# A change to a kernel

A Trainium2 kernel in Tile. Each change is traced through the code before it is run; then its result is given, and at the end why.

## The inputs

From the reference program:

~~~python
D_MODEL = 2048
BATCH = 1
SEQ = 256
DEPTH = 1
HEAD_DIM = 128
GDN_HEADS = 8
MOBA_HEADS = 8
GDN_WIDTH = GDN_HEADS * HEAD_DIM
MOBA_WIDTH = MOBA_HEADS * HEAD_DIM
MIX_WIDTH = GDN_WIDTH + MOBA_WIDTH
CONV_WIDTH = 4
GDN_CHUNK = 64
MOBA_BLOCK = 256
MOBA_TOPK = 3
MOBA_Q_CHUNK = 32
N_GROUPS = 4
EXPERTS_PER_GROUP = 8
N_EXPERTS = N_GROUPS * EXPERTS_PER_GROUP
TOPK_IN_GROUP = 2
D_EXPERT = 512
EXPERT_ROW_BLOCK = 128
RMS_EPS = 1e-6
NEG_INF = -1e30
IN_SPLITS = (GDN_WIDTH, GDN_WIDTH, GDN_WIDTH, GDN_WIDTH, GDN_HEADS, GDN_HEADS, MOBA_WIDTH, MOBA_WIDTH, MOBA_WIDTH)
IN_PROJ_WIDTH = 4 * GDN_WIDTH + 2 * GDN_HEADS + 3 * MOBA_WIDTH
kernel_name = 'hybrid_gdn_moba_hier_moe_block'
_drawn_inputs = setup_inputs
def setup_inputs(seed: int = 0) -> dict:
    key = jax.random.key(seed)
    ks = jax.random.split(key, 20)
    f32 = jnp.float32
    def nrm(k, shape, scale):
        return jax.random.normal(k, shape, f32) * scale
    x = nrm(ks[0], (BATCH, SEQ, D_MODEL), 1.0)
    norm_mix_w = 1.0 + nrm(ks[1], (DEPTH, D_MODEL), 0.02)
    w_in = nrm(ks[2], (DEPTH, D_MODEL, IN_PROJ_WIDTH), D_MODEL ** -0.5)
    gdn_conv_w = nrm(ks[3], (DEPTH, CONV_WIDTH, 3 * GDN_WIDTH), CONV_WIDTH ** -0.5)
    gdn_A_log = jnp.log(jax.random.uniform(ks[4], (DEPTH, GDN_HEADS), f32, 1.0, 16.0))
    dt = jnp.exp(jax.random.uniform(ks[5], (DEPTH, GDN_HEADS), f32, float(np.log(1e-3)), float(np.log(1e-1))))
    gdn_dt_bias = dt + jnp.log(-jnp.expm1(-dt))
    gdn_out_norm_w = 1.0 + nrm(ks[6], (DEPTH, HEAD_DIM), 0.02)
    moba_out_norm_w = 1.0 + nrm(ks[7], (DEPTH, HEAD_DIM), 0.02)
    w_out = nrm(ks[8], (DEPTH, MIX_WIDTH, D_MODEL), MIX_WIDTH ** -0.5)
    norm_ffn_w = 1.0 + nrm(ks[9], (DEPTH, D_MODEL), 0.02)
    w_router_group = nrm(ks[10], (DEPTH, D_MODEL, N_GROUPS), D_MODEL ** -0.5)
    b_router_group = nrm(ks[11], (DEPTH, N_GROUPS), 0.01)
    w_router_expert = nrm(ks[12], (DEPTH, D_MODEL, N_EXPERTS), D_MODEL ** -0.5)
    b_router_expert = nrm(ks[13], (DEPTH, N_EXPERTS), 0.01)
    w_expert_gate = nrm(ks[14], (DEPTH, N_EXPERTS, D_MODEL, D_EXPERT), D_MODEL ** -0.5)
    w_expert_up = nrm(ks[15], (DEPTH, N_EXPERTS, D_MODEL, D_EXPERT), D_MODEL ** -0.5)
    w_expert_down = nrm(ks[16], (DEPTH, N_EXPERTS, D_EXPERT, D_MODEL), D_EXPERT ** -0.5)
    norm_final_w = 1.0 + nrm(ks[17], (D_MODEL,), 0.02)
    return {'x': x, 'norm_mix_w': norm_mix_w, 'w_in': w_in, 'gdn_conv_w': gdn_conv_w,
            'gdn_A_log': gdn_A_log, 'gdn_dt_bias': gdn_dt_bias, 'gdn_out_norm_w': gdn_out_norm_w,
            'moba_out_norm_w': moba_out_norm_w, 'w_out': w_out, 'norm_ffn_w': norm_ffn_w,
            'w_router_group': w_router_group, 'b_router_group': b_router_group,
            'w_router_expert': w_router_expert, 'b_router_expert': b_router_expert,
            'w_expert_gate': w_expert_gate, 'w_expert_up': w_expert_up,
            'w_expert_down': w_expert_down, 'norm_final_w': norm_final_w}
def setup_inputs(seed=0):
    import zlib
    import numpy as np
    out = dict(_drawn_inputs(seed))
    spreads = {}
    factors = {'gdn_out_norm_w': 3.711,
     'b_router_group': 23.316,
     'norm_final_w': 7.977,
     'moba_out_norm_w': 3.942,
     'norm_ffn_w': 2.849,
     'b_router_expert': 8.0}
    for name, (base, spread) in spreads.items():
        noise = np.random.default_rng([zlib.crc32(name.encode()), seed]).standard_normal(out[name].shape)
        drawn = base * np.exp(spread * noise) if base else spread * noise
        out[name] = jnp.asarray(drawn.astype(out[name].dtype))
    for name, factor in factors.items():
        out[name] = (out[name] * factor).astype(out[name].dtype)
    return out
~~~

## The kernel

This version passes the check below. Parts that the changes do not touch are left out, as marked.

~~~python
import itertools
from contextlib import ExitStack
import concourse.bass as bass
import concourse.tile as tile
from concourse import mybir
from concourse._compat import with_exitstack
F32 = mybir.dt.float32
F32R = mybir.dt.float32r
BF = mybir.dt.bfloat16
I32 = mybir.dt.int32
AF = mybir.ActivationFunctionType
OP = mybir.AluOpType
AX = mybir.AxisListType
PSUM = bass.MemoryType.PSUM
DRAM = bass.MemoryType.DRAM
D = 2048
T = 256
HD = 128
NK = D // 128
NE = 32
EB, NATB = 8, 3
FE = 512
SL = 64
EPS = 1e-6
BIG = 1e30
NX, NA = 2, 5
FIRST = "x" * NX + "a" * NA + "mrm"
ROUND = "x" * NX + "a" * NA + "mm"
NQ = NE // 4
PFI, PF0 = 3, 1
XA, XB = 2, 4
WARM = (10, 4, 4)
HT = 4
COLS = ((0, 512), (512, 512), (1024, 512), (1536, 256), (1792, 256))
OVG = 3
BS = 128 * 128 + 128
def bcast_rows(ap, offset, n, parts=128):
    return bass.AP(tensor=ap.tensor, offset=ap.offset + offset, ap=[[0, parts], [1, n]])
@with_exitstack
def tile_block(ctx, tc, x, norm_mix_w, w_in, conv_w, A_log, dt_bias, gonw, monw, w_out, nfw,
               w_rg, b_rg, w_re, b_re, w_g, w_u, w_d, nfinal, out, dbg=None):
    nc = tc.nc
    def dump(name, ap):
        if dbg is not None and name in dbg:
            nc.sync.dma_start(dbg[name], ap)
    pool = ctx.enter_context
    cst = pool(tc.tile_pool(name="cst", bufs=1))
    xp = pool(tc.tile_pool(name="xp", bufs=1))
    pp = pool(tc.tile_pool(name="pp", bufs=1, space=PSUM))
    drp = pool(tc.tile_pool(name="drp", bufs=1, space=DRAM))
    wxm = pool(tc.tile_pool(name="wxm", bufs=1, reuse_waits="tile"))
    rawp = pool(tc.tile_pool(name="rawp", bufs=1, reuse_waits="tile"))
    lstk = ExitStack()
    late = lstk.enter_context(tc.tile_pool(name="late", bufs=1))
    ring = lstk.enter_context(tc.tile_pool(name="ring", bufs=1))
    xtp = pool(tc.tile_pool(name="xtp", bufs=1, side="right", reuse_waits="tile"))
    pre = ExitStack()
    prc = pre.enter_context(tc.tile_pool(name="prc", bufs=1, side="right"))
    order = ExitStack()
    order.enter_context(tc.manual_schedule())
    def ps_proj(name):
        return pp.tile([128, 512], F32, name=name, tag="pj", bufs=4)
    def ps_tmp(name):
        return pp.tile([128, 512], F32, name=name, tag="pt", bufs=4)
    xs = xp.tile([128, 2, D], F32, name="xs")
    xv = x.rearrange("o (b p) d -> (o p) b d", p=128)
    def load_x(c0, n):
        for b in range(2):
            nc.sync.dma_start(xs[:, b, c0:c0 + n], xv[:, b, c0:c0 + n])
    rn = xp.tile([16, 128], F32, name="rn")
    nc.sync.dma_start(rn, norm_mix_w.rearrange("o (c p) -> (o c) p", p=128))
    load_x(0, 512)
    di = prc.tile([128, 128], I32, name="di")
    nc.gpsimd.iota(di, pattern=[[1, 128]], base=0, channel_multiplier=-1)
    ident = cst.tile([128, 128], F32, name="ident")
    nc.vector.tensor_scalar(ident, di, 0.0, None, op0=OP.is_equal)
    mhalf = cst.tile([128, 16], F32, name="mhalf")
    nc.vector.memset(mhalf, -0.5)
    ones1 = prc.tile([128, 1], F32, name="ones1")
# ... lines 80 to 82 left out
    nfe = cst.tile([128, 16], F32, name="nfe")
    colw = prc.tile([128, 114], F32, name="colw")
    nfr = prc.tile([128, 16], F32, name="nfr")
# ... lines 86 to 89 left out
    xhl = [[xtp.tile([128, NK // 2, T], F32R, name="xt" + c, tag="xw", bufs=2 * NX) for _ in range(2)] for c in "hl"]
    xh, xl = ([t[k // 8][:, k % 8] for k in range(NK)] for t in xhl)
    work = pre.enter_context(tc.tile_pool(name="work", bufs=1, side="right"))
    def wt(name, shape, tag=None, bufs=2, dt=F32):
        return work.tile(shape, dt, name=name, tag=tag or name, bufs=bufs)
    r0 = wt("r0", [128, 128], "E", EB)
    nc.gpsimd.dma_start(r0[0:96], conv_w.rearrange("o t (c p) -> (o t c) p", p=128))
    nc.gpsimd.dma_start(r0[96:97], gonw)
    nc.gpsimd.dma_start(r0[97:98], monw)
    r1 = wt("r1", [16, 128], "E", EB)
    nc.gpsimd.dma_start(r1, nfw.rearrange("o (c p) -> (o c) p", p=128))
    wba = wt("wba", [128, NK, 16], "E", EB)
    nc.gpsimd.dma_start(wba, w_in[0, :, 4096:4112].rearrange("(k p) c -> p k c", p=128))
    aexp = prc.tile([128, 8], F32, name="aexp")
    dtb = prc.tile([128, 8], F32, name="dtb")
    wr = late.tile([128, NK, 36], F32, name="wr")
    brow = cst.tile([128, 36], F32, name="brow")
    tile_of = lambda k: slice(k // 8 * 1024 + k % 8, k // 8 * 1024 + k % 8 + 1017, 8)
    def later_loads():
        nc.sync.dma_start(aexp, bcast_rows(A_log, 0, 8))
        nc.sync.dma_start(dtb, bcast_rows(dt_bias, 0, 8))
        yield
        nc.sync.dma_start(wr[:, :, 0:4], w_rg.rearrange("o (k p) n -> (o p) k n", p=128))
        yield
        nc.sync.dma_start(wr[:, :, 4:36], w_re.rearrange("o (k p) n -> (o p) k n", p=128))
        yield
        nc.sync.dma_start(nfe.rearrange("p (h k) -> p h k", k=8), nfw.rearrange("o (h p k) -> (o p) h k", p=128, k=8))
        nc.sync.dma_start(brow[:, 0:4], bcast_rows(b_rg, 0, 4))
        nc.sync.dma_start(brow[:, 4:36], bcast_rows(b_re, 0, 32))
        yield
    ss = prc.tile([128, 2, 4], F32, name="ss")
    rr = prc.tile([128, 2], F32, name="rr")
    R = prc.tile([128, T], F32, name="R")
    def norm_steps():
        for q in range(4):
            for b in range(2):
                sq = wt("sq", [128, 512], "nat", NATB)
                xq = xs[:, b, q * 512:(q + 1) * 512]
                if (q + b) % 2 == 0:
                    nc.scalar.activation(sq, xq, AF.Square, accum_out=ss[:, b, q:q + 1])
                else:
                    nc.vector.scalar_tensor_tensor(sq, xq, 1.0, xq, op0=OP.mult, op1=OP.mult, accum_out=ss[:, b, q:q + 1])
                yield
        nc.vector.reduce_sum(rr, ss, axis=AX.X)
        nc.vector.tensor_scalar(rr, rr, 1.0 / D, EPS, op0=OP.mult, op1=OP.add)
        nc.gpsimd.tensor_tensor(rr, rr, mhalf[:, 0:2], op=OP.pow)
        yield
        dg = wt("dg", [128, 3, 128], "E", EB)
# ... lines 138 to 140 left out
        for _ in range(3):
# ... lines 142 to 145 left out
    def x_step(k):
        pt = ps_tmp("px")
        for b in range(2):
            nc.tensor.transpose(pt[:, b * 128:(b + 1) * 128], xs[:, b, k * 128:(k + 1) * 128], ident)
        nc.scalar.activation(xh[k], pt[:, 0:256], AF.Copy, scale=nmc(k))
        nc.vector.scalar_tensor_tensor(xl[k], pt[:, 0:256], nmc(k), xh[k].bitcast(F32),
                                       op0=OP.mult, op1=OP.subtract)
    GK, GQ, GV, GZ, MQ, MK, MV = 1024, 0, 2048, 3072, 4112, 5136, 6160
# ... lines 154 to 158 left out
    RAWB, SPB = 4, 6
    def load(n):
        kind, hf = chunks[n // 16]
        src = w_out if kind == "wo" else w_in
        c0, k0 = base[kind] + hf * 512, n % 16
        t = rawp.tile([128, 2, 512], F32, name="w_raw", tag="raw", bufs=RAWB)
        if n in (4, 6, 8):
            load_x(256 * n - 512, 512)
        v = src[0, k0 * 128:(k0 + 2) * 128, c0:c0 + 512].rearrange("(k p) c -> p k c", p=128)
        for i in (0, 1) if n == 0 else [slice(0, 2)]:
            nc.sync.dma_start(t[:, i], v[:, i])
        raws[n], raws[n + 1] = t[:, 0], t[:, 1]
    def split(n):
        hi = ring.tile([128, 512], F32R, name="w_hi", tag="hi", bufs=SPB)
        nc.scalar.copy(hi, raws[n])
        lo = ring.tile([128, 512], F32R, name="w_lo", tag="lo", bufs=SPB)
        nc.vector.tensor_sub(lo, raws.pop(n), hi.bitcast(F32))
        splits[n] = (hi, lo)
    NT = 16 * len(chunks)
    ahead = [0, 0]
    def stream(n):
        while ahead[0] < min(NT, n + 2 * RAWB, 2 * n + 8):
            load(ahead[0])
            ahead[0] += 2
        while ahead[1] < min(NT, n + SPB - 1, 2 * n + 1):
            split(ahead[1])
            ahead[1] += 1
    def unit_T(pb, n):
        k = n % 16
        wh, wl = splits.pop(n)
        for c in range(4):
            o, cs = quarter(pb, c), slice(c * 128, (c + 1) * 128)
            nc.tensor.matmul(o, wh[:, cs], xh[k], start=(k == 0 and c % 2 == 0), stop=False, skip_group_check=True)
            nc.tensor.matmul(o, wh[:, cs], xl[k], start=False, stop=False, skip_group_check=True)
        for c in range(4):
            o, cs = quarter(pb, c), slice(c * 128, (c + 1) * 128)
            nc.tensor.matmul(o, wl[:, cs], xh[k], start=False, stop=(k == NK - 1), skip_group_check=True)
    def unit_N(pb, n, ah, al):
        k = n % 16
        wh, wl = splits.pop(n)
        for b in range(2):
            bs = slice(b * 128, (b + 1) * 128)
            nc.tensor.matmul(pb[b], ah[:, bs], wh, start=(k == 0), stop=False)
            nc.tensor.matmul(pb[b], al[:, bs], wh, start=False, stop=False)
        for b in range(2):
            nc.tensor.matmul(pb[b], ah[:, b * 128:(b + 1) * 128], wl, start=False, stop=(k == NK - 1))
    tasks = []
    clock = [0]
    def push(gen, delay=0, tail=False):
        tasks.append([clock[0] + delay, gen, tail])
    def tick(budget=3):
        clock[0] += 1
        for t in list(tasks):
            if not budget:
                break
            if t[0] <= clock[0]:
                budget -= 1
                try:
                    t[0] = clock[0] + (next(t[1]) or GAP)
                except StopIteration:
                    tasks.remove(t)
    GAP = 2
    tri_ = wt("tri", [128, 2, 128], "E", EB)
    tri_le, tri_gt = tri_[:, 0], tri_[:, 1]
    stri_bf = cst.tile([128, 128], BF, name="stri_bf")
    ones_bf = cst.tile([128, 128], BF, name="ones_bf")
    NEGD = prc.tile([128, 384], F32, name="NEGD")
    iot = cst.tile([128, SL], F32, name="iot")
    dsc = cst.tile([128, 32], F32, name="dsc")
    idc = prc.tile([128, 8, 32], F32, name="idc")
    dY = drp.tile([1, 8 * BS], F32, name="dY")
    wbs = wt("wbs", [128, NK, 32], "E", EB, F32R)
    beta = prc.tile([128, 2, 8], F32, name="beta")
    negG = prc.tile([128, 2, 8], F32, name="negG")
    suf = prc.tile([128, 8], F32, name="suf")
    drow = drp.tile([2, 8, 2, 128], F32, name="drow")
    pba = ps_tmp("pba")
    fold = prc.tile([32, 16], F32, name="fold")
    def more_consts():
        nc.gpsimd.iota(iot, pattern=[[1, SL]], base=1, channel_multiplier=0, allow_small_or_imprecise_dtypes=True)
# ... lines 239 to 265 left out
    def ba_step(k):
        nc.tensor.matmul(pba[0:32, 0:256], wbs[:, k, :], xh[k], start=(k == 0), stop=False, skip_group_check=True)
        nc.tensor.matmul(pba[0:16, 0:256], wbs[:, k, 0:16], xl[k], start=False, stop=(k == NK - 1),
                         skip_group_check=True)
    def decay_task():
# ... lines 271 to 306 left out
        gg = prc.tile([128, 2, 8], F32, name="gg")
# ... lines 308 to 314 left out
        rows = prc.tile([128, 2, 8, 2], F32, name="rows")
# ... lines 316 to 322 left out
        rsb = prc.tile([32, 128], F32, name="rsb")
# ... lines 324 to 327 left out
    E = {}
# ... lines 329 to 353 left out
    def quarter(pb, h):
        return pb[h // 2][:, (h % 2) * 256:(h % 2) * 256 + 256]
# ... lines 356 to 374 left out
    def qk_task(hf, la, pb):
        c0 = base["gk"] if la == 0 else base["gq"]
        sqs = []
        def dst(h):
            if la == 0:
                kq[4 * hf + h] = wt("kq", [128, 2, T], "kq", 5)
            return kq[4 * hf + h][:, la]
# ... lines 382 to 409 left out
        drk = drp.tile([16, 128], F32, name=f"drk{hf}")
        nc.sync.dma_start(drk, rks)
        yield
        RN = [wt("RN", [128, 2, T], "YY", 4) for _ in range(4)]
# ... lines 414 to 419 left out
        for h in range(4):
            H = 4 * hf + h
# ... lines 422 to 435 left out
    def side_step():
        if side:
            try:
                next(side[0])
            except StopIteration:
                side.pop(0)
    def inverse(hf):
        UB = wt("UB", [128, 32, 32], "nat", NATB)
        for g in range(4):
            nc.sync.dma_start(UB[32 * g:32 * g + 32], blocks(dU[hf], 0, 32))
        YB = wt("YB", [128, 8, 32], "YB", 1)
        nc.vector.tensor_copy(YB, idc)
        for _ in range(6):
# ... lines 449 to 460 left out
    def heads(hf):
        for h in range(4):
            y = wt("YY", [128, 2, 2, 128], "YY", 4)
            YY[4 * hf + h] = y
            nc.sync.dma_start(y[:, 1], square(dY, h))
            push(head_task(4 * hf + h), 5)
            yield 1
    dU = [drp.tile([1, 8 * BS], F32, name=f"dU{hf}") for hf in range(2)]
    def square(t, h):
        return bass.AP(tensor=t.tensor, offset=t.offset + 2 * h * BS, ap=[[128, 128], [BS, 2], [1, 128]])
    def blocks(t, off, rows):
        return bass.AP(tensor=t.tensor, offset=t.offset + off, ap=[[BS // 4, 32], [128, rows], [1, 32]])
    def v_task(hf, pb):
        vs = {}
        def dst(h):
            vs[h] = wt("vT", [128, T], "s2", 4)
            return vs[h]
        yield from conv_silu(pb, base["gv"] // 128 + 4 * hf, dst)
        yield 1
        for h in range(4):
            H = 4 * hf + h
# ... lines 482 to 488 left out
    def z_evac(hf, pb):
        z = wt("zs", [128, 2, 512], "nat", NATB)
        for b in range(2):
            nc.scalar.activation(z[:, b], pb[b], AF.Silu, scale=rr[:, b:b + 1])
        for h in range(4):
            zs[4 * hf + h] = z[:, :, h * 128:(h + 1) * 128]
    def out_head(og, h, wcol):
        pt = ps_tmp("pto")
        for b in range(2):
            nc.tensor.transpose(pt[:, b * 128:(b + 1) * 128], og[:, b], ident)
        mh, ml = mx["h", h // 8][:, h % 8], mx["l", h // 8][:, h % 8]
        nc.scalar.activation(mh, pt[:, 0:256], AF.Copy, scale=wcol)
        nc.vector.scalar_tensor_tensor(ml, pt[:, 0:256], wcol, mh.bitcast(F32),
                                       op0=OP.mult, op1=OP.subtract)
    done = [0]
    def head_task(H):
        e, y = E[H], YY[H]
        L0, A0, L1, A1 = e[:, 0:2], e[:, 2:4], e[:, 4], e[:, 5]
        U = [L0[:, 0], L1]
        nc.vector.transpose(y[:, 0].rearrange("p b t -> p (b t)"), y[:, 1].rearrange("p b t -> p (b t)"))
        ZT = wt("ZT", [128, 2, 64], "ZT", 4)
# ... lines 510 to 573 left out
    def mkq_task(hf, la, pb):
        for h in range(4):
            if la == 0:
                kq[8 + 4 * hf + h] = wt("mkq", [128, 2, T], "kq", 5)
            nc.vector.tensor_mul(kq[8 + 4 * hf + h][:, la], quarter(pb, h), R)
            if h % 2:
                yield 1
        if la:
            push(att_task(hf), 1)
    def att_task(hf):
        halves = ((0, slice(0, 128)), (1, slice(128, 384)))
        mxs = {}
        for h in range(6):
            if h < 4:
                H = 4 * hf + h
# ... lines 589 to 601 left out
            if 1 <= h < 5:
                H = 4 * hf + h - 1
# ... lines 604 to 608 left out
            if h >= 2:
                H = 4 * hf + h - 2
# ... lines 611 to 617 left out
    def mix_done(hf):
        half[hf] += 1
        if half[hf] == 2:
            push(pv_task(hf, 2 - hf), 2 - hf)
    def mv_evac(hf, pb):
        mvv[hf] = wt("mv", [128, 2, 512], "nat", NATB)
        for b in range(2):
            nc.scalar.activation(mvv[hf][:, b], pb[b], AF.Copy, scale=rr[:, b:b + 1])
    def pv_task(hf, gap):
        pos, ogs, sos = {}, {}, {}
        for h in range(8):
            if h < 4:
                H = 4 * hf + h
                v_ = mvv[hf][:, :, h * 128:(h + 1) * 128]
                P = PT[H][:, 1]
                po = ps_tmp("pmo")
                nc.tensor.matmul(po[:, 0:128], P[:, 0:128], v_[:, 0], start=True, stop=True, skip_group_check=True)
                nc.tensor.matmul(po[:, 128:256], P[:, 128:256], v_[:, 0], start=False, stop=False,
                                 skip_group_check=True)
                nc.tensor.matmul(po[:, 128:256], P[:, 256:384], v_[:, 1], start=False, stop=True,
                                 skip_group_check=True)
                og = wt("mog", [128, 2, 128], "og", 4)
# ... lines 640 to 645 left out
            if 1 <= h < 5:
                so = sos[h - 1]
                nc.vector.tensor_scalar(so, so, 1.0 / HD, EPS, op0=OP.mult, op1=OP.add)
                nc.gpsimd.tensor_tensor(so, so, mhalf[:, 0:2], op=OP.pow)
            if 2 <= h < 6:
                i = h - 2
# ... lines 652 to 659 left out
    def keep_warm(n):
        pw = ps_tmp("pw")
        for _ in range(n):
            nc.tensor.matmul(pw[:, 0:128], ident, ident, start=True, stop=True)
# ... lines 664 to 666 left out
    def column_steps():
        pc = ps_tmp("pc")
        nc.tensor.transpose(pc[:, 0:98], r0[:98], ident[:98, :98])
        nc.tensor.transpose(pc[:, 128:144], r1, ident[:16, :16])
        nc.vector.tensor_copy(colw[:, 0:98], pc[:, 0:98])
        nc.vector.tensor_copy(nfr, pc[:, 128:144])
        yield
        nc.scalar.copy(wbs[:, :, 0:16], wba)
        nc.vector.tensor_sub(wbs[:, :, 16:32], wba, wbs[:, :, 0:16].bitcast(F32))
        yield
    while ahead[0] < 8:
        load(ahead[0])
        ahead[0] += 2
# ... lines 680 to 687 left out
    for n in range(16 * 14):
        kind, hf = chunks[n // 16]
        k = n % 16
        if k == 0:
# ... lines 692 to 694 left out
        if n >= 4:
            next(norms, None)
        side_step()
        stream(n)
        if kind in ("gz", "mv"):
            unit_N(pb, n, xh[k], xl[k])
        else:
            unit_T(pb, n)
        if n >= 2:
            next(columns, None)
        if 6 <= n < NK + 6:
            ba_step(n - 6)
        if n >= 6:
            next(more_loads, None)
        if n == 0:
            for i in range(2):
                t = wxm.tile([128, 2, NK // 2, T], F32R, name="mhl", tag="wm", bufs=2)
                mx["h", i], mx["l", i] = t[:, 0], t[:, 1]
        if n >= 6:
            next(consts, None)
        side_step()
        tick()
        if n == NK + 6:
            push(decay_task())
        if k == 15:
            if kind == "gk":
                push(qk_task(hf, 0, pb))
            elif kind == "gq":
                push(qk_task(hf, 1, pb))
            elif kind == "gv":
                push(v_task(hf, pb))
            elif kind == "gz":
                z_evac(hf, pb)
            elif kind == "mk":
                push(mkq_task(hf, 0, pb), 8 if hf == 0 else 0)
            elif kind == "mq":
                push(mkq_task(hf, 1, pb))
            else:
                mv_evac(hf, pb)
                mix_done(hf)
    r2 = cst.tile([128, 2], F32, name="r2")
    s2p = cst.tile([128, 2, 4], F32, name="s2p")
    prt = ps_tmp("prt")
    prv = prt[:, 0:72].rearrange("p (b n) -> p b n", b=2)
    def transpose_x2(k, pt):
        for b in range(2):
            nc.tensor.transpose(pt[:, b * 128:(b + 1) * 128], xs[:, b, k * 128:(k + 1) * 128], ident)
        return pt
    def route(k, xt):
        for b in range(2):
            nc.tensor.matmul(prv[:, b], xt[:, b * 128:(b + 1) * 128], wr[:, k], start=(k == 0 and b == 0),
                             stop=(k == NK - 1), skip_group_check=True)
    def last_columns(pb):
# ... lines 748 to 751 left out
        xt = {k: ring.tile([128, 512], F32, name="xt4", tag="hi", bufs=SPB)[:, 0:256] for k in range(12, 16)}
        pt = {k: transpose_x2(k, (ps_proj if k % 2 else ps_tmp)("px2"))[:, 0:256] for k in range(12, 16)}
        sl = slice(1536, 2048)
        nc.scalar.activation(pb[0], xs[:, 0, sl], AF.Square, accum_out=s2p[:, 0, 3:4])
        for k in range(12, 16):
            if k % 2:
                nc.scalar.copy(xt[k], pt[k])
            else:
                nc.vector.tensor_copy(xt[k], pt[k])
            route(k, xt[k])
        nc.vector.scalar_tensor_tensor(pb[1], xs[:, 1, sl], 1.0, xs[:, 1, sl], op0=OP.mult, op1=OP.mult,
                                       accum_out=s2p[:, 1, 3:4])
    def residual(c, pb):
        n = 512
        for c0 in range(c * 512, (c + 1) * 512, n):
            for b in range(2):
                nc.vector.tensor_add(xs[:, b, c0:c0 + n], xs[:, b, c0:c0 + n], pb[b][:, c0 - c * 512:c0 - c * 512 + n])
        for b in range(2):
            nc.scalar.activation(pb[b], xs[:, b, c * 512:(c + 1) * 512], AF.Square, accum_out=s2p[:, b, c:c + 1])
    def router_task(c):
        xts = {}
        for k in range(4 * c, 4 * c + 6):
            if k < 4 * c + 4:
                pt = transpose_x2(k, ps_tmp("px2"))
                xts[k] = late.tile([128, T], F32, name="xt", bufs=3)
                if k % 2:
                    nc.scalar.copy(xts[k], pt[:, 0:256])
                else:
                    nc.vector.tensor_copy(xts[k], pt[:, 0:256])
            if k > 4 * c + 1:
                route(k - 2, xts[k - 2])
            yield 1
    wx, ready = {"x": []}, []
    kinds = itertools.chain(FIRST, itertools.cycle(ROUND))
    def raw_tiles(n):
        return [rawp.tile([128, 2, 512], F32, name="acc", tag="raw", bufs=RAWB) for _ in range(n)]
    def wslot(kind=None):
        kind = kind or next(kinds)
        if kind == "r":
            return raw_tiles(4)
        if kind == "x":
            if len(wx["x"]) < 2 * NX:
                ts = [xtp.tile([128, 2048], F32, name="wx", tag="xw", bufs=2 * NX) for _ in range(2)]
            else:
                ts = wx["x"][-2 * NX:][:2]
            wx["x"] += ts
        elif kind == "a":
            ts = [wx["a"].tile([128, 4096], F32, name="we", tag="we", bufs=NA)]
        else:
            ts = [wxm.tile([128, 4096], F32, name="wm", tag="wm", bufs=2)]
        return [t.rearrange("p (k c) -> p k c", c=512) for t in ts]
    def fetch(srcs):
        ks = [next(kinds) for _ in srcs]
        yield ks[0]
        a, b = [wslot(k) for k in ks]
        if len(a) == len(b) == 2:
            a, b = [a[0], b[0]], [a[1], b[1]]
        steps = [(i / len(ts), j, t, src[:, i * 8 // len(ts):(i + 1) * 8 // len(ts)])
                 for j, (ts, src) in enumerate(zip((a, b), srcs)) for i, t in enumerate(ts)]
        for i, (_, j, t, v) in enumerate(sorted(steps, key=lambda s: s[:2])):
            if i:
                yield ks[j]
            nc.sync.dma_start(t, v)
        yield [[ts[i * len(ts) // 8][:, i % (8 // len(ts))] for i in range(8)] for ts in (a, b)]
    def quad_loads(g):
        es = range(4 * g, 4 * g + 4)
        for half in range(2):
            for w in (w_g, w_u):
                for es2 in (es[:2], es[2:]):
                    yield from fetch([w[0, e, half * 1024:(half + 1) * 1024, :].rearrange("(p k) c -> p k c", k=8)
                                      for e in es2])
        for es2 in (es[:2], es[2:]):
            if g == NQ - 1 and es2 == es[2:]:
                for c0, n in COLS:
                    if c0 % 1024 == 0:
                        rooms = [wslot() for _ in es2]
                    out = []
                    for e, ts in zip(es2, rooms):
                        i = c0 // 512 % 2
                        t = ts[i] if len(ts) == 2 else ts[0][:, 4 * i:4 * i + 4]
                        v = t[:, :, c0 % 512:c0 % 512 + n]
                        nc.sync.dma_start(v, w_d[0, e, :, c0:c0 + n].rearrange("(f p) c -> p f c", p=128))
                        out.append([v[:, f] for f in range(4)])
                    yield out
                return
            for half in range(2):
                yield from fetch([w_d[0, e, half * 256:(half + 1) * 256, :]
                                  .rearrange("(p k) c -> p k c", k=2).rearrange("p k (i c) -> p (k i) c", c=512)
                                  for e in es2])
    loads = (t for g in range(NQ) for t in quad_loads(g))
    asked = [next(loads)]
    def load_step():
        t = next(loads)
        while not isinstance(t, str):
            ready.append(t)
            t = next(loads, "")
        asked[0] = t
    def weights():
        while not ready:
            load_step()
        return ready.pop(0)
    due = 0
    for n in range(16 * 14, NT):
        _, c = chunks[n // 16]
        if n % 16 == 0:
# ... lines 857 to 860 left out
        if n % 16 == 15:
            if c < 3:
                residual(c, pb)
                push(router_task(c), 2, True)
            else:
                while tasks:
                    tick(8)
                last_columns(pb)
        if "a" not in wx and all(t[2] for t in tasks):
            pre.close()
            wx["a"] = pool(tc.tile_pool(name="wxa", bufs=1, side="right", reuse_waits="tile"))
        else:
            may = {"x": n >= 16 * 14 + PF0, "a": "a" in wx, "m": n >= NT - 7, "r": False}
            if may[asked[0]] and n >= due:
                due = max(due, n - 4) + (PFI if asked[0] == "x" else 2 * PFI)
                load_step()
    dump("x2", xs)
    lstk.close()
    ep = pool(tc.tile_pool(name="ep", bufs=1, reuse_waits="tile"))
    st = lambda n, shape, dt=F32: ep.tile(shape, dt, name=n)
    def one_hots(g):
        oh = ep.tile([128, 2, 4, SL], F32R, name="oh", bufs=1)
        for b in range(2):
            nc.vector.tensor_tensor(oh[:, b], iot[:, None, :].to_broadcast([128, 4, SL]),
                                    slot[:, b, 4 * g:4 * g + 4, None].to_broadcast([128, 4, SL]), op=OP.is_equal)
        return oh
    def pieces(name, shape):
        return [ep.tile(shape, F32R, name=name + c, tag="part" + c, bufs=2) for c in "hl"]
    def parts(half, h, engine=nc.vector):
        src = xs[:, :, half * 1024:(half + 1) * 1024].rearrange("p b (i k) -> p b k i", k=8)[:, :, 2 * h:2 * h + 2]
        hi, lo = pieces("x", [128, 2, 2, 128])
        nc.scalar.copy(hi, src)
        engine.tensor_sub(lo, src, hi.bitcast(F32))
        return hi, lo
    def to_hidden(ph, k0):
        hT = ep.tile([128, 2, 4 * SL], F32, name="hT", bufs=HT)
        nc.vector.tensor_tensor(hT, ph.rearrange("p (k s) -> p k s", k=2),
                                nfe[:, k0:k0 + 2, None].to_broadcast([128, 2, 4 * SL]), op=OP.mult)
        return hT
    def gather(oh, half, h, xp=None):
        ph = ps_tmp("ph")
        hi, lo = xp or parts(half, h)
        for w in (hi, lo):
            for b in range(2):
                for i in range(2):
                    nc.tensor.matmul(ph[:, i * 256:(i + 1) * 256], w[:, b, i],
                                     oh[:, b].rearrange("p e s -> p (e s)"), start=(w is hi and i + b == 0),
                                     stop=(w is lo and b == 1), skip_group_check=True)
        return to_hidden(ph, 8 * half + 2 * h)
    def hidden(pgu, half, hT, h, pr, ws):
        for i in range(2):
            kk = 2 * h + i
            for j in range(2):
                c0 = (2 * pr + j) * SL
                nc.tensor.matmul(pgu[j * SL:(j + 1) * SL], hT[:, i, c0:c0 + SL], ws[j][kk],
                                 start=(half + kk == 0), stop=(half == 1 and kk == 7))
    def banks():
        return [[ps_proj("pgate"), ps_proj("pup")] for _ in range(2)]
    def first_part():
        oh, pgu = one_hots(0), banks()
        ws = weights()
        hTs = []
        for h in range(4):
            hTs.append(gather(oh, 0, h, first_parts.pop(0) if first_parts else None))
            hidden(pgu[0][0], 0, hTs[h], h, 0, ws)
        return oh, pgu, hTs
    while 2 * len(ready) < len(FIRST):
        load_step()
    first_parts = [parts(0, h, nc.gpsimd) for h in range(2)]
    nc.vector.reduce_sum(r2, s2p, axis=AX.X)
    nc.vector.tensor_scalar(r2, r2, 1.0 / D, EPS, op0=OP.mult, op1=OP.add)
    nc.gpsimd.tensor_tensor(r2, r2, mhalf[:, 0:2], op=OP.pow)
    lg = st("lg", [128, 2, 36])
    for b in range(2):
        nc.vector.scalar_tensor_tensor(lg[:, b], prv[:, b], r2[:, b:b + 1], brow, op0=OP.mult, op1=OP.add)
    dump("lg", lg)
    keep_warm(WARM[0])
    gl, el = lg[:, :, 0:4], lg[:, :, 4:36].rearrange("p b (g e) -> p b g e", e=8)
    G4, G1, E8, E1 = [128, 2, 4], [128, 2, 1], [128, 2, 4, 8], [128, 2, 4, 1]
    gm, ogr, gone = st("gm", G1), st("ogr", G4), st("gone", G1)
    m1, m2, o1, o2, eone, em = st("m1", E1), st("m2", E1), st("o1", E8), st("o2", E8), st("eone", E1), st("em", E8)
    def first_max(src, shape, mx, oh, one):
        idx = dsc[:, 32 - shape[-1]:32]
        idx = (idx[:, None, :] if len(shape) == 3 else idx[:, None, None, :]).to_broadcast(shape)
        nc.vector.reduce_max(mx, src, axis=AX.X)
        yield
        nc.vector.tensor_tensor(oh, src, mx.to_broadcast(shape), op=OP.is_equal)
        yield
        nc.vector.tensor_mul(oh, oh, idx)
        yield
        nc.vector.reduce_max(one, oh, axis=AX.X)
        yield
        nc.vector.tensor_tensor(oh, oh, one.to_broadcast(shape), op=OP.is_equal)
        yield
    groups = first_max(gl, G4, gm, ogr, gone)
    for _ in first_max(el, E8, m1, o1, eone):
        next(groups, None)
    nc.vector.scalar_tensor_tensor(em, o1, -BIG, el, op0=OP.mult, op1=OP.add)
    ogb = ogr[:, :, :, None].to_broadcast(E8)
# ... lines 960 to 962 left out
    def count(i, o):
        M = Mi[i]
        nc.vector.tensor_mul(M.rearrange("p b (g e) -> p b g e", e=8), o, ogb)
        nc.tensor.matmul(pq[:, 0:32], stri_bf, M[:, 0], start=(i == 0), stop=(i == 1), skip_group_check=True)
        nc.tensor.matmul(pq[:, 32:64], ones_bf, M[:, 0], start=False, stop=False, skip_group_check=True)
        nc.tensor.matmul(pq[:, 32:64], stri_bf, M[:, 1], start=False, stop=(i == 1), skip_group_check=True)
        for b in range(2):
            nc.tensor.matmul(pn[:, 0:32], ones_bf, M[:, b], start=(i == 0 and b == 0), stop=(i == 1 and b == 1))
    second = first_max(em, E8, m2, o2, eone)
    next(second)
    count(0, o1)
    keep_warm(WARM[1])
    for _ in second:
        pass
    count(1, o2)
    keep_warm(WARM[2])
    nc.vector.tensor_add(Mb, Mi[0], Mi[1])
    slot = st("slot", [128, 2, 32])
# ... lines 981 to 985 left out
    GM = GMr[:, :, 0:32]
# ... lines 987 to 1009 left out
    nc.vector.reduce_sum(nov, k8, axis=AX.X)
    novi = st("novi", [1, 1], I32)
    nc.vector.tensor_copy(novi, nov[0:1])
    nc.scalar.activation(t4, t4, AF.Silu)
    GO = st("GO", [128, 2, 32])
    nc.vector.scalar_tensor_tensor(GO, slot, SL + 0.5, GM, op0=OP.is_gt, op1=OP.mult)
    dump("GM", GM)
    dump("slot", slot)
    order.close()
    pool(tc.manual_schedule(engines={mybir.EngineType.SP}))
    def overflow():
        room = [wslot(k)[0][:, 0:4] for k in (next(kinds), next(kinds))]
        n = nc.values_load(novi, min_val=0, max_val=7)
        with tc.If(n > 0):
            with tc.For_i(0, n, 1):
                nc.vector.tensor_copy(iot, iot)
                cur = ep.tile([128, 1], F32, name="ov_cur")
                nc.vector.reduce_max(cur, key, axis=AX.X)
                oh = ep.tile([128, 32], F32, name="ov_oh")
                nc.vector.tensor_scalar(oh, key, cur, None, op0=OP.is_equal)
                go = ep.tile([128, 2], F32, name="ov_go")
                gs = ep.tile([128, 2, 32], F32, name="ov_gs")
                nc.vector.tensor_mul(gs, GO, oh[:, None, :].to_broadcast([128, 2, 32]))
                nc.vector.reduce_sum(go, gs, axis=AX.X)
                nc.vector.tensor_mul(oh, oh, key)
                nc.vector.tensor_sub(key, key, oh)
                ei = ep.tile([1, 1], I32, name="ov_ei")
                nc.vector.tensor_scalar(ei, cur[0:1], -1.0, 32.0, op0=OP.mult, op1=OP.add)
                e = nc.sync.value_load(ei, min_val=0, max_val=NE - 1)
                pgu = [[ps_proj(f"ovg{b}"), ps_proj(f"ovu{b}")] for b in range(2)]
                for q in range(4):
                    r0 = q // 2 * 1024
                    for i, w in enumerate((w_g, w_u)):
                        nc.sync.dma_start(room[i], w[0, bass.ds(e, 1), r0:r0 + 1024, :]
                                          .rearrange("o (p k) c -> (o p) k c", k=8)[:, q % 2 * 4:q % 2 * 4 + 4])
                    for h in range(2):
                        ph = ps_tmp("ph")
                        for kk in range(2):
                            for b in range(2):
                                nc.tensor.transpose(ph[:, kk * 256 + b * 128:kk * 256 + (b + 1) * 128],
                                                    xs[:, b, tile_of(4 * q + 2 * h + kk)], ident)
                        hT = to_hidden(ph, 4 * q + 2 * h)
                        for i in range(2):
                            for kk in range(2):
                                k = 2 * h + kk
                                for b in range(2):
                                    nc.tensor.matmul(pgu[b][i], hT[:, kk, b * 128:(b + 1) * 128], room[i][:, k],
                                                     start=(q + k == 0), stop=(q + k == 6))
                hgT = []
                for b in range(2):
                    hg = ep.tile([128, 512], F32, name="hg")
                    nc.scalar.activation(hg, pgu[b][0], AF.Silu, scale=r2[:, b:b + 1])
                    nc.vector.scalar_tensor_tensor(hg, pgu[b][1], r2[:, b:b + 1], hg, op0=OP.mult, op1=OP.mult)
                    pht = ps_tmp("pht")
                    for f in range(4):
                        nc.tensor.transpose(pht[:, f * 128:(f + 1) * 128], hg[:, f * 128:(f + 1) * 128], ident)
                    hgT.append(ep.tile([128, 4, 128], F32, name="hgT", bufs=2))
                    nc.scalar.copy(hgT[b].rearrange("p f s -> p (f s)"), pht)
                for c in range(4):
                    wt = room[c % 2]
                    nc.sync.dma_start(wt, w_d[0, bass.ds(e, 1), :, c * 512:(c + 1) * 512]
                                      .rearrange("o (f p) c -> (o p) f c", p=128))
                    for b in range(2):
                        py = ps_tmp("ovy")
                        for f in range(4):
                            nc.tensor.matmul(py, hgT[b][:, f], wt[:, f], start=(f == 0), stop=(f == 3))
                        nc.vector.scalar_tensor_tensor(acc(b, c * 512), py, go[:, b:b + 1], acc(b, c * 512),
                                                       op0=OP.mult, op1=OP.add)
    def acc(b, c0, n=512):
        return wx["acc"][2 * b + c0 // 1024][:, c0 // 512 % 2, c0 % 512:c0 % 512 + n]
    def quad(g, last):
        oh, pgu, hTs = start.pop()
        GT, sl = [], []
        for half in range(2):
            nxt = []
            for i in range(2):
                for pr in range(2):
                    if (g, half, i, pr) == (0, 0, 0, 0):
                        continue
                    ws = weights()
                    for h in range(4):
                        hidden(pgu[pr][i], half, hTs[h], h, pr, ws)
                        if i + pr == 2 and half == 0:
                            nxt.append(gather(oh, 1, h))
            hTs = nxt
            if half == 0:
                for pr in range(2):
                    pgt = ps_tmp("pgt")
                    ohp = [oh[:, b, 2 * pr:2 * pr + 2].rearrange("p e s -> p (e s)").bitcast(F32) for b in range(2)]
                    for b in range(2):
                        nc.tensor.matmul(pgt[:, 256:289], ohp[b], GMr[:, b], start=(b == 0), stop=(b == 1),
# ... lines 1101 to 1103 left out
                    GT.append(ep.tile([128, 2, 128], F32R, name="GT", bufs=2))
                    nc.scalar.copy(GT[pr].rearrange("p b t -> p (b t)"), pgt[:, 0:256])
                    sl.append(ep.tile([128, 2], F32, name="sl", bufs=4))
# ... lines 1107 to 1112 left out
        for pr in range(2):
            hg = ep.tile([128, 512], F32, name="hg")
            nc.scalar.activation(hg, pgu[pr][0], AF.Silu, scale=sl[pr][:, 0:1])
            nc.vector.scalar_tensor_tensor(hg, pgu[pr][1], sl[pr][:, 0:1], hg, op0=OP.mult, op1=OP.mult)
            pht = ps_tmp("pht")
            for f in range(4):
                f0 = f * 128 if last and pr else f // 2 * 256 + f % 2
                nc.tensor.transpose(pht[:, f * 128:(f + 1) * 128],
                                    hg[:, f0:f0 + 128] if last and pr else hg[:, f0:f0 + 255:2], ident)
            hgT.append(ep.tile([128, 4, 128], F32, name="hgT", bufs=2))
            nc.scalar.copy(hgT[pr].rearrange("p f s -> p (f s)"), pht)
        if not last and g != OVG:
            noh = one_hots(g + 1)
            nhT = [gather(noh, 0, h) for h in range(4)]
        if g == 0:
            wx["acc"] = raw_tiles(4)
        def combine(pr, c0, n, py, then=None):
            yh, yl = (t[:, 0:n] for t in pieces("y", [128, 512]))
            nc.scalar.activation(yh, py[:, 0:n], AF.Copy, scale=sl[pr][:, 1:2])
            nc.vector.scalar_tensor_tensor(yl, py[:, 0:n], sl[pr][:, 1:2], yh.bitcast(F32), op0=OP.mult, op1=OP.subtract)
            for b in range(2):
                pc = ps_tmp("pcm")
                nc.tensor.matmul(pc[:, 0:n], GT[pr][:, b], yh, start=True, stop=False)
                nc.tensor.matmul(pc[:, 0:n], GT[pr][:, b], yl, start=False, stop=True)
                nc.vector.tensor_add(acc(b, c0, n), acc(b, c0, n) if g + pr else xs[:, b, c0:c0 + n], pc[:, 0:n])
                if then:
                    then(b, c0, n, pc)
        for pr in range(1 if last else 2):
            py = [ps_proj(f"py{c}") for c in range(4)]
            for f in range(4):
                if f % 2 == 0:
                    ws = weights()
                for c in range(4):
                    for j in range(2):
                        nc.tensor.matmul(py[c][j * SL:(j + 1) * SL], hgT[pr][:, f, j * SL:(j + 1) * SL],
                                         ws[j][f % 2 * 4 + c], start=(f == 0), stop=(f == 3))
            for c in range(4):
                combine(pr, c * 512, 512, py[c])
        if not last:
            if g == OVG:
                overflow()
                noh = one_hots(g + 1)
                nhT = [gather(noh, 0, h) for h in range(4)]
            start.append((noh, banks(), nhT))
            return
        fnb = [ep.tile([128, 512], F32, name="fnb", tag="hT", bufs=HT) for _ in range(4)]
        for c in range(4):
            nc.gpsimd.dma_start(fnb[c][0:1], nfinal[c * 512:(c + 1) * 512].rearrange("(o d) -> o d", o=1))
            nc.gpsimd.partition_broadcast(fnb[c], fnb[c][0:1], channels=128)
        sf = cst.tile([128, 2, len(COLS)], F32, name="sf")
        rf = cst.tile([128, 2], F32, name="rf")
        def norm_part(b, c0, n, pc):
            i = [c for c, _ in COLS].index(c0)
            nc.scalar.activation(pc[:, 0:n], acc(b, c0, n), AF.Square, accum_out=sf[:, b, i:i + 1])
            nc.vector.tensor_mul(acc(b, c0, n), acc(b, c0, n), fnb[c0 // 512][:, c0 % 512:c0 % 512 + n])
# ... lines 1168 to 1176 left out
        nc.vector.tensor_scalar(rf, rf, 1.0 / D, EPS, op0=OP.mult, op1=OP.add)
        nc.gpsimd.tensor_tensor(rf, rf, mhalf[:, 0:2], op=OP.pow)
        ov_ = out.rearrange("o (b p) d -> (o p) b d", p=128)
        for b in range(2):
            for q in range(4):
                a = acc(b, q * 512)
                if q % 2:
                    nc.scalar.activation(a, a, AF.Copy, scale=rf[:, b:b + 1])
                else:
                    nc.vector.tensor_scalar(a, a, rf[:, b:b + 1], None, op0=OP.mult)
                nc.sync.dma_start(ov_[:, b, q * 512:(q + 1) * 512], a)
    for g in range(NQ):
        quad(g, g == NQ - 1)
_INS = ['x', 'norm_mix_w', 'w_in', 'gdn_conv_w', 'gdn_A_log', 'gdn_dt_bias', 'gdn_out_norm_w', 'moba_out_norm_w',
        'w_out', 'norm_ffn_w', 'w_router_group', 'b_router_group', 'w_router_expert', 'b_router_expert',
        'w_expert_gate', 'w_expert_up', 'w_expert_down', 'norm_final_w']
_OUTS = [((1, 256, 2048), 'float32')]
def kernel(**inputs):
    import numpy as _np
    import concourse.bacc as _bacc
    import concourse.tile as _tile
    from concourse import mybir as _mybir
    from concourse.bass_utils import run_bass_kernel_spmd as _run
    nc = _bacc.Bacc("TRN2", target_bir_lowering=False, num_devices=1)
    arrays, args = {}, []
    for name in _INS:
        a = _np.ascontiguousarray(inputs[name])
        arrays[f"in_{name}_dram"] = a
        args.append(nc.dram_tensor(f"in_{name}_dram", a.shape, _mybir.dt.from_np(a.dtype), kind="ExternalInput").ap())
    for i, (shape, dtype) in enumerate(_OUTS):
        dt = _mybir.dt.from_np(_np.dtype(dtype))
        args.append(nc.dram_tensor(f"out_{i}_dram", shape, dt, kind="ExternalOutput").ap())
    with _tile.TileContext(nc) as tc:
        tile_block(tc, *args)
    r = _run(nc, [arrays], core_ids=[0])
    got = tuple(r.results[0][f"out_{i}_dram"] for i in range(len(_OUTS)))
    return got[0]
~~~

## The check

Each version is built for the chip and then run in the instruction-level simulator with its race detector on. The run must end, and the outputs must be finite and agree with the reference within bounds. A version can fail by a data race, a semaphore race, a deadlock, NaN or inf, wrong values, a read of memory that it has not written, or a refusal by the build. The simulator fills memory that was never written with NaN and refuses most reads of bytes that still belong to an earlier tile. Tile gives a tile its slot at its first write; tiles of one tag take their slots in the order in which the code first writes them, while other ready work may be reordered; a deadlock over slots is found when the kernel is built.

## Change 1, to the kernel above

~~~diff
--- before.py
+++ after.py
@@ -29,10 +29,9 @@
 NQ = NE // 4
 PFI, PF0 = 3, 1
 XA, XB = 2, 4
-WARM = (10, 4, 4)
+WARM = (10, 2, 2)
 HT = 4
 COLS = ((0, 512), (512, 512), (1024, 512), (1536, 256), (1792, 256))
-OVG = 3
 BS = 128 * 128 + 128
 def bcast_rows(ap, offset, n, parts=128):
     return bass.AP(tensor=ap.tensor, offset=ap.offset + offset, ap=[[0, parts], [1, n]])
@@ -781,12 +780,15 @@
             if k > 4 * c + 1:
                 route(k - 2, xts[k - 2])
             yield 1
-    wx, ready = {"x": []}, []
-    kinds = itertools.chain(FIRST, itertools.cycle(ROUND))
+    def kind_from(n):
+        return itertools.islice(itertools.chain(FIRST, itertools.cycle(ROUND)), n, None)
+    wx, ready, used = {"x": []}, [], [0]
     def raw_tiles(n):
         return [rawp.tile([128, 2, 512], F32, name="acc", tag="raw", bufs=RAWB) for _ in range(n)]
-    def wslot(kind=None):
-        kind = kind or next(kinds)
+    def next_kind():
+        used[0] += 1
+        return next(kind_from(used[0] - 1))
+    def wslot(kind):
         if kind == "r":
             return raw_tiles(4)
         if kind == "x":
@@ -801,7 +803,7 @@
             ts = [wxm.tile([128, 4096], F32, name="wm", tag="wm", bufs=2)]
         return [t.rearrange("p (k c) -> p k c", c=512) for t in ts]
     def fetch(srcs):
-        ks = [next(kinds) for _ in srcs]
+        ks = [next_kind() for _ in srcs]
         yield ks[0]
         a, b = [wslot(k) for k in ks]
         if len(a) == len(b) == 2:
@@ -824,7 +826,7 @@
             if g == NQ - 1 and es2 == es[2:]:
                 for c0, n in COLS:
                     if c0 % 1024 == 0:
-                        rooms = [wslot() for _ in es2]
+                        rooms = [wslot(next_kind()) for _ in es2]
                     out = []
                     for e, ts in zip(es2, rooms):
                         i = c0 // 512 % 2
@@ -838,13 +840,17 @@
                 yield from fetch([w_d[0, e, half * 256:(half + 1) * 256, :]
                                   .rearrange("(p k) c -> p k c", k=2).rearrange("p k (i c) -> p (k i) c", c=512)
                                   for e in es2])
-    loads = (t for g in range(NQ) for t in quad_loads(g))
-    asked = [next(loads)]
+    gen = [0, quad_loads(0)]
+    asked = [next(gen[1])]
     def load_step():
-        t = next(loads)
-        while not isinstance(t, str):
+        if asked[0] is None:
+            gen[0] += 1
+            gen[1] = quad_loads(gen[0])
+            next(gen[1])
+        t = next(gen[1])
+        while t is not None and not isinstance(t, str):
             ready.append(t)
-            t = next(loads, "")
+            t = next(gen[1], None)
         asked[0] = t
     def weights():
         while not ready:
@@ -919,17 +925,18 @@
     def first_part():
         oh, pgu = one_hots(0), banks()
         ws = weights()
-        hTs = []
+        hTs = [gather(oh, 0, h, first_parts[h]) for h in range(2)]
         for h in range(4):
-            hTs.append(gather(oh, 0, h, first_parts.pop(0) if first_parts else None))
             hidden(pgu[0][0], 0, hTs[h], h, 0, ws)
-        return oh, pgu, hTs
+            if h < 2:
+                hTs.append(gather(oh, 0, h + 2))
+        return oh, hTs, pgu
     while 2 * len(ready) < len(FIRST):
         load_step()
-    first_parts = [parts(0, h, nc.gpsimd) for h in range(2)]
     nc.vector.reduce_sum(r2, s2p, axis=AX.X)
     nc.vector.tensor_scalar(r2, r2, 1.0 / D, EPS, op0=OP.mult, op1=OP.add)
     nc.gpsimd.tensor_tensor(r2, r2, mhalf[:, 0:2], op=OP.pow)
+    first_parts = [parts(0, h, nc.gpsimd) for h in range(2)]
     lg = st("lg", [128, 2, 36])
     for b in range(2):
         nc.vector.scalar_tensor_tensor(lg[:, b], prv[:, b], r2[:, b:b + 1], brow, op0=OP.mult, op1=OP.add)
@@ -1017,12 +1024,11 @@
     dump("slot", slot)
     order.close()
     pool(tc.manual_schedule(engines={mybir.EngineType.SP}))
-    def overflow():
-        room = [wslot(k)[0][:, 0:4] for k in (next(kinds), next(kinds))]
-        n = nc.values_load(novi, min_val=0, max_val=7)
-        with tc.If(n > 0):
+    def overflow(n, noh):
+        room = [wslot(next_kind())[0][:, 0:4] for _ in range(2)]
+        if True:
             with tc.For_i(0, n, 1):
-                nc.vector.tensor_copy(iot, iot)
+                nc.vector.tensor_copy(noh, noh)
                 cur = ep.tile([128, 1], F32, name="ov_cur")
                 nc.vector.reduce_max(cur, key, axis=AX.X)
                 oh = ep.tile([128, 32], F32, name="ov_oh")
@@ -1078,7 +1084,8 @@
     def acc(b, c0, n=512):
         return wx["acc"][2 * b + c0 // 1024][:, c0 // 512 % 2, c0 % 512:c0 % 512 + n]
     def quad(g, last):
-        oh, pgu, hTs = start.pop()
+        oh, hTs, pgu = start.pop()
+        pgu = pgu or banks()
         GT, sl = [], []
         for half in range(2):
             nxt = []
@@ -1121,7 +1128,7 @@
                                     hg[:, f0:f0 + 128] if last and pr else hg[:, f0:f0 + 255:2], ident)
             hgT.append(ep.tile([128, 4, 128], F32, name="hgT", bufs=2))
             nc.scalar.copy(hgT[pr].rearrange("p f s -> p (f s)"), pht)
-        if not last and g != OVG:
+        if not last and g < NQ - 2:
             noh = one_hots(g + 1)
             nhT = [gather(noh, 0, h) for h in range(4)]
         if g == 0:
@@ -1149,11 +1156,8 @@
             for c in range(4):
                 combine(pr, c * 512, 512, py[c])
         if not last:
-            if g == OVG:
-                overflow()
-                noh = one_hots(g + 1)
-                nhT = [gather(noh, 0, h) for h in range(4)]
-            start.append((noh, banks(), nhT))
+            if g < NQ - 2:
+                start.append((noh, nhT, None))
             return
         fnb = [ep.tile([128, 512], F32, name="fnb", tag="hT", bufs=HT) for _ in range(4)]
         for c in range(4):
@@ -1185,8 +1189,23 @@
                 else:
                     nc.vector.tensor_scalar(a, a, rf[:, b:b + 1], None, op0=OP.mult)
                 nc.sync.dma_start(ov_[:, b, q * 512:(q + 1) * 512], a)
-    for g in range(NQ):
-        quad(g, g == NQ - 1)
+    def last_quad(noh, xps):
+        start.append((noh, [gather(noh, 0, h, xps[h] if h < 2 else None) for h in range(4)], None))
+        quad(NQ - 1, True)
+    for g in range(NQ - 1):
+        quad(g, False)
+    noh = one_hots(NQ - 1)
+    first_parts = [parts(0, h) for h in range(2)]
+    n = nc.values_load(novi, min_val=0, max_val=7)
+    seen = used[0], len(wx["x"]), list(gen)
+    with tc.If(n < 1) as some:
+        last_quad(noh, first_parts)
+    with some.Else():
+        used[0], gen[:] = seen[0], seen[2]
+        del wx["x"][seen[1]:]
+        overflow(n, noh)
+        asked[0] = None
+        last_quad(noh, first_parts)
 _INS = ['x', 'norm_mix_w', 'w_in', 'gdn_conv_w', 'gdn_A_log', 'gdn_dt_bias', 'gdn_out_norm_w', 'moba_out_norm_w',
         'w_out', 'norm_ffn_w', 'w_router_group', 'b_router_group', 'w_router_expert', 'b_router_expert',
         'w_expert_gate', 'w_expert_up', 'w_expert_down', 'norm_final_w']
~~~

### Trace

1. The hunks in order.
   - `WARM` becomes (10,2,2), which means fewer `keep_warm` matmuls in a `pt` bank. `OVG` is removed.
   - `kinds` is replaced by the counter `used` with `next_kind`. `wslot` now needs a kind.
   - `loads` becomes `gen=[index, generator]`, and `asked[0]` is None at the end of a quad.
   - `first_part` gathers h=0,1 first and returns `(oh, hTs, pgu)`. Its `first_parts` are made after the `pow`.
   - `overflow(n, noh)` loses its own `If` and copies `noh` in place.
   - `quad` unpacks the new order and calls `banks()` itself. Quad 6 prepares no successor.
   - The tail makes `noh` (tag `oh`, 1 slot) and `first_parts` (tags `parth`, `partl`, 2 slots each). It then emits the last quad in `If(n < 1)` and again in `Else`.

2. `keep_warm` writes `pw` with `start=True, stop=True`, and the printed lines read nothing from it. Its count changes no value.

3. Does the kind counter give the same sequence? `next_kind` returns entry `used[0]-1` after its increment, starting at entry 0. FIRST has 10 entries (xx aaaaa mrm) and ROUND has 9. The sequence is as before until the overflow would have taken two kinds. Names agree, and `overflow` and the COLS rooms both pass a kind.

4. Does `load_step` skip or repeat a load?
   - First trip: `asked=[next(gen[1])]` eats the first kind string, and the next `next` issues a DMA.
   - Middle trip: after a list, `next` yields the following fetch's `ks[0]`, with two kinds already drawn.
   - End of a quad: `next(gen[1], None)` gives None and draws no kind. The following call opens quad g+1, eats its first string and goes on.
   - In the projection loop `may[asked[0]]` would fail on None. Quad 0 holds 12 lists and its fifth needs kind "r", which `may` refuses, so None is not reached there.

5. Is the saved state exact at `seen`? Each of quads 0 to 6 makes 8 gate/up lists and 4 down lists. Each of these also calls `weights()` 8+4 times, counting the one in `first_part`. Seven quads take 84 lists. After the five prefetched lists, loading is on demand, one list at a time, so the 84th pop leaves `ready` empty. Then `gen[0]=6`, its generator is exhausted, `asked[0]` is None and `used[0]` is 168. Restoring `gen[:]` with an exhausted generator is harmless because `asked[0] = None` opens a fresh quad 7.

6. What do the overflow rooms get? (168-10) mod 9 = 5, and ROUND[5] and ROUND[6] are "a". Each tile of 4096 floats becomes [128,8,512], and `[0][:, 0:4]` is the [128,4,512] that the DMAs fill. `del wx["x"][seen[1]:]` restores the x rotation as well. Shapes and room choice are sound.

7. `first_part` under the manual order: gather 0, gather 1, hidden 0, gather 2, hidden 1, gather 3. `parts(0,2)` needs a `parth` slot, and gather 0 is its holder's last reader and stands earlier on TensorE. Four `hT` are live, equal to `HT`. No cycle arises. The return order agrees with `oh, hTs, pgu = start.pop()`; the line that fills `start` is left out.

8. `pgu = pgu or banks()` takes the four `pj` tiles after the previous `py` tiles have been combined. The lists from `first_part` are truthy and are kept. No bank is shared by two live tiles.

9. `tensor_copy(noh, noh)` reads and writes exactly the same SBUF bytes. The Trainium skill's warning about VectorE's two-port modes concerns partial overlap, which this is not. The values are 0 and 1, and the tile was written by `one_hots(NQ-1)` before the branches. `oh` is not requested again inside the last quad, so its single slot can stay held across both branches.

10. Overflow is now last before quad 7. `key`, `GO`, `r2` and `acc` are set before, and each pass adds into `acc`. Its PSUM use is four `pj` tiles and rotating `pt` tiles, as before. Addition order changes only rounding.

11. `If` is directly followed by `some.Else()`. The pools `sf`, `rf`, `hT`, `GT` and `we` are requested separately in each branch, and those tiles belong to one branch only. Lines of `quad` are partly left out, so its COLS consumption is not judged.

12. Can `first_parts` be shared by the branches? `pieces(...)` has `bufs=2`. The two calls before the branch are written by `nc.scalar.copy(hi, src)` and the `tensor_sub`, so both slots of `parth` and both of `partl` are occupied on entry to `If`.

13. Inside `If`, `last_quad` gathers h=0 and h=1 from `xps`. At h=2 it passes None, so `hi, lo = xp or parts(half, h)` asks for a third pair. That write needs a slot of `first_parts[0]`.

14. When is that slot released? A tile's release depends on all its accessors. `first_parts[0]` has another accessor, gather 0 in `Else`, emitted after the whole `If` body. The body is scheduled as one unit and cannot borrow instructions from outside. So `parts(0,2)` waits for a release that waits for `Else`, which follows the body containing `parts(0,2)`.

15. Could a spare slot break the ring? The tag has 2 slots, both held, and `combine`'s "y" pieces use the same tags. The knot is in the `If` branch. A release reckoned separately per branch would untie it, and no printed line shows one.

16. Weighing: the load bookkeeping, the rooms and `noh` close on printed lines. The one fault that survives is the pair of `first_parts` slots held across both branches while the first branch asks for a third. It would be met when the kernel is built and does not depend on timing. The forecast is a slot deadlock, with real doubt over how a release is placed for a tile read in both branches.

Verdict before the run: it deadlocks (chance of passing: 43 in 100).

### Result

The version deadlocked.

~~~text
DeadlockException: Deadlock detected!
Tile xh_9971 (needed by I-9973, InstTensorCopy from kernel.py::898) is waiting for a slot of tag 'parth' of pool 'ep' (bufs=2); all of that tag's slots are held by xh_9925, xh_9929.
Tile we_10167 (needed by I-10169, InstDMACopy from kernel.py::816) is waiting for a slot of tag 'we' (without tag= or offset=, a tile's tag is its name) of pool 'wxa' (bufs=5); all of that tag's slots are held by we_10004, we_10005, we_10064, we_10065, we_10166.
If the tiles on a line above must be live at the same time, raise bufs= for their tag or give some of them another tag.
  line 1228, in kernel: with _tile.TileContext(nc) as tc:
~~~

## Trying a fix

Steps 12 to 14 found it: xh_9925 and xh_9929 are the hi tiles of `first_parts`, and xh_9971 is `parts(0, 2)` inside the `If`. The `we` line follows from it: the stalled gathers hold up the matmuls that free those slots. Each branch must make its own pieces.

~~~diff
--- before.py
+++ after.py
@@ -1190,15 +1190,14 @@
                     nc.vector.tensor_scalar(a, a, rf[:, b:b + 1], None, op0=OP.mult)
                 nc.sync.dma_start(ov_[:, b, q * 512:(q + 1) * 512], a)
-    def last_quad(noh, xps):
-        start.append((noh, [gather(noh, 0, h, xps[h] if h < 2 else None) for h in range(4)], None))
+    def last_quad(noh):
+        start.append((noh, [gather(noh, 0, h) for h in range(4)], None))
         quad(NQ - 1, True)
     for g in range(NQ - 1):
         quad(g, False)
     noh = one_hots(NQ - 1)
-    first_parts = [parts(0, h) for h in range(2)]
     n = nc.values_load(novi, min_val=0, max_val=7)
     seen = used[0], len(wx["x"]), list(gen)
     with tc.If(n < 1) as some:
-        last_quad(noh, first_parts)
+        last_quad(noh)
     with some.Else():
         used[0], gen[:] = seen[0], seen[2]
@@ -1206,5 +1205,5 @@
         overflow(n, noh)
         asked[0] = None
-        last_quad(noh, first_parts)
+        last_quad(noh)
 _INS = ['x', 'norm_mix_w', 'w_in', 'gdn_conv_w', 'gdn_A_log', 'gdn_dt_bias', 'gdn_out_norm_w', 'moba_out_norm_w',
         'w_out', 'norm_ffn_w', 'w_router_group', 'b_router_group', 'w_router_expert', 'b_router_expert',
~~~

Every `parth` and `partl` tile of the last quad is now written and last read within one branch, so two slots rotate as in the earlier quads. `noh` still spans both branches, but nothing there asks for tag `oh` again. No space is added. The remaining risk is a fault the build had not reached: slots passed from the `If` body to the `Else` body, or the left-out consumption of the COLS lists. The odds favour a pass. Chance of passing: 80 in 100.

The patched version passed the check.

The run confirms that the build completes and the check passes, on the simulator and not on a chip, once no piece spans both branches. The `we` requests are unchanged, so that line was a consequence. Reading xh_9971 as a tile of the `If` was an inference, since the message names no branch. The patch cures the fault. It gives up the one split made before `values_load` for both branches. The try's "must" is too strict: the message also names a larger `bufs=` or another tag for some of the tiles, which was not tried here and would need room in SBUF.

## Why change 1 failed

The deciding rule is Tile's: a tile's release depends on all its accessors, and an `If` block is scheduled as one unit. A slot read again in `Else` is therefore not free for a request in the `If` body. Before the change no branch stood around the last quad: only `first_part` read pieces made early, and `overflow` asked for none.

On a chip. The build stops while the instructions are being ordered, so no program exists and nothing reaches a chip.

The trace in hindsight. The forecast was right, and steps 12 to 14 decided it. The results fit the doubt of step 15 being settled against "a release reckoned separately per branch": with the pair kept across the branches the build stopped, and without it the build went through.

What step 11 calls "pools" are tile tags and, for `sf` and `rf`, tile names. The recount agrees: 84 lists take 168 kinds, (168-10) mod 9 = 5, and entries 5 and 6 of `ROUND` are both "a". The patched version keeps this bookkeeping, so steps 4 to 6 stand there too. The trace did not predict the `we` line.

Step 7's "under the manual order" rests on the call of `first_part`, which is left out. Step 11 leaves the COLS consumption unjudged for the same reason, and the patched version passed with it as it was.

To carry over. When a tile made before an `If` is read in `Else`, count the slots of its tag: a request for that tag inside the `If` body cannot rely on the tile's slot, because the later readers still hold it.
